# A change to a kernel

A Trainium2 kernel in raw Bass. Each change is traced through the code before it is run; then its result is given, and at the end why.

## The inputs

From the reference program:

~~~python
D_MODEL = 1024
BATCH = 1
SEQ = 512
DEPTH = 2
DEC_BATCH = 8
DEC_SEQ = 1
PAST_LEN = 4096
PAGE_SIZE = 128
GLA_HEADS = 4
GLA_DK = 48
GLA_DV = 96
GLA_LOWRANK = 16
GLA_TAU = 16.0
RET_HEADS = 4
RET_DK = 48
RET_DV = 96
ROPE_BASE = 10000.0
HGRN_HEADS = 4
HGRN_DK = 64
HGRN_DV = 64
MIX_WIDTH = GLA_HEADS * GLA_DV + RET_HEADS * RET_DV + HGRN_HEADS * HGRN_DV
IN_SIZES = (GLA_HEADS * GLA_DK, GLA_HEADS * GLA_DK, GLA_HEADS * GLA_DV, GLA_HEADS * GLA_DV, GLA_LOWRANK,
            RET_HEADS * RET_DK, RET_HEADS * RET_DK, RET_HEADS * RET_DV, RET_HEADS * RET_DV,
            HGRN_HEADS * HGRN_DK, HGRN_HEADS * HGRN_DK, HGRN_HEADS * HGRN_DV, HGRN_HEADS * HGRN_DV)
N_IN = sum(IN_SIZES)
CHUNK = 64
PEER_HEADS = 8
PEER_DQ = 256
N_KEYS = 128
N_EXPERTS = N_KEYS * N_KEYS
PEER_TOPK = 16
PEER_BLOCK = 128
PLE_DIM = 256
ALPHA = (2 * DEPTH) ** 0.25
BETA = (8 * DEPTH) ** -0.25
NORM_EPS = 1e-5
kernel_name = 'hymba_gla_retnet_hgrn2_peer_step'
~~~

The reference program's inputs, by name, type and shape:

~~~text
x_prompt: float32 [1, 512, 1024]
x_sample: float32 [8, 1, 1024]
p_prompt: float32 [2, 1, 512, 256]
p_sample: float32 [2, 8, 1, 256]
state_gla: float32 [2, 8, 4, 48, 96]
state_ret: float32 [2, 8, 4, 48, 96]
state_hgrn: float32 [2, 8, 4, 64, 64]
w_in: float32 [2, 1024, 3344]
gla_w_gate: float32 [2, 16, 192]
gla_b_gate: float32 [2, 192]
gla_norm: float32 [2, 4, 96]
ret_norm: float32 [2, 4, 96]
hgrn_lb_logits: float32 [2, 256]
hgrn_norm: float32 [2, 4, 64]
w_out: float32 [2, 1024, 1024]
ln1_g: float32 [2, 1024]
ln1_b: float32 [2, 1024]
ln2_g: float32 [2, 1024]
ln2_b: float32 [2, 1024]
peer_w_q: float32 [2, 1024, 2048]
peer_subkeys: float32 [2, 8, 2, 128, 128]
peer_u: float32 [2, 16384, 1024]
peer_v: float32 [2, 16384, 1024]
ple_proj: float32 [2, 256, 1024]
ple_gate: float32 [2, 1024, 1024]
~~~

## The kernel

This version passes the check below. Parts that the changes do not touch are left out, as marked.

~~~python
import concourse.bass as bass
from concourse import mybir
from contextlib import ExitStack
D, T, NP, NS = 1024, 520, 512, 8
KT = D // 128
HP, HT = 256, 264
CH = 16
NC = HP // CH
CT = 128 // CH
DEPTH = 2
ALPHA = (2 * DEPTH) ** 0.25
EPS = 1e-5
PH, TOPK, NKEY = 8, 16, 128
SLOTS = PH * TOPK
NEXP = NKEY * NKEY
STEPS4 = 4
WID = [128, 128, 128, 128, 8]
# ... lines 18 to 24 stand in the diff
VCOL = [0, 192, 768, 896, 384, 576]
SEQ = [4, 5, 0, 1, 2, 3]
STEPS = [[0, 1], [2, 3], [4, 5, 6, 7], [8, 9, 10, 11], [12, 13, 14, 15], []]
HEADS = {4: [4, 5], 5: [6, 7], 0: [0, 1], 1: [2, 3], 2: [8], 3: [9]}
ORDER = [s for f in SEQ for s in HEADS[f]]
# ... lines 30 to 37 left out
CONSTS = {}
_at = 0
for _n, _w in (("ident", 128), ("perm", 128), ("onesg", 96), ("onesh", 128), ("dmat", 512), ("cos", 520),
               ("sin", 520), ("chunkmask", HT), ("mask16", 8), ("causal", 256), ("rqdec", 256),
# ... lines 42 to 51 left out
ROWS = []
FIRST = {}
STEP_AT = []
for _s in range(STEPS4):
    STEP_AT.append(len(ROWS))
    for _l in range(2):
        FIRST[2 * _s + _l] = len(ROWS)
        ROWS += [("b", 2 * _s + _l, j) for j in range(SLOTS)]
        if _l == 0 and _s % 2:
            FIRST["s", _s // 2] = len(ROWS)
            ROWS += [("s", _s // 2, t) for t in range(NS)]
# ... lines 63 to 68 stand in the diff
         3: ("e3", 1, 1, [2, 4]), 4: ("e4", 1, 1, [3])}
BEFORE = [[], [0], [1], [2]]
MIXED = [1, 2, 3, None]
AFTER = [[], [], [], [3]]
# ... lines 73 to 94 left out
def gate_no(e, c, n):
    tiles = EMBED[e][3]
    return 4 * (X_NO[e, tiles[0]] - 1) + c * len(tiles) + tiles.index(n)
# ... lines 98 to 102 left out
def mixer_stages(s):
# ... lines 104 to 110 left out
    for i, f in enumerate(SEQ):
# ... lines 112 to 118 left out
        before = HEADS[SEQ[i - 1]] if i else []
        out += [(("c", s, h), 3.6 * w) for h in before + (HEADS[f] if i == 5 else [])]
# ... lines 121 to 138 left out
def _spread(stages, first, last):
    total = sum(w for _, w in stages)
# ... lines 141 to 144 left out
for _key, _ in mixer_stages(0):
# ... lines 146 to 150 left out
for _s in range(STEPS4):
# ... lines 152 to 154 left out
    _lead = LAG + 1 if BEFORE[_s] else 30
    _spread(_own, STEP_AT[_s] + _lead, STEP_AT[_s] + (196 if MIXED[_s] is not None else 70))
    for _e in AFTER[_s]:
        _spread(embedding_stages(_e), FIRST[2 * _s + 1] + LAG + 3, FIRST[2 * _s + 1] + 100)
SEARCH = {}
def _searches(g, ticks):
    for i in range(PH * 4):
        SEARCH.setdefault(ticks[i], []).append((g, i // 4, i % 4))
SEARCHED_FIRST = 2
for _i in range((PH - SEARCHED_FIRST) * 4):
    SEARCH.setdefault(6 + _i, []).append((0, SEARCHED_FIRST + _i // 4, _i % 4))
for _s in range(STEPS4):
    _a = STEP_AT[_s] + (30 if _s == 0 else 0)
    _searches(2 * _s + 1, [_a + i * (1 if _s == 0 else 2) for i in range(PH * 4)])
    if _s + 1 < STEPS4:
        _last = STEP_AT[_s + 1] - 4
        _ticks, _t = [], 0
        for _i in range(PH * 4):
            _from = TICK["s", _s + 1, _i // 8] + 2
            _t = max(_t + 1, _from)
            _ticks.append(max(_t, _last - (PH * 4 - _i) * 2))
        for _i in range(PH * 4 - 2, -1, -1):
# ... lines 177 to 179 left out
for _L in range(DEPTH):
    _a = STEP_AT[2 * _L + 1] + 66
# ... lines 182 to 184 left out
_order = [x for t in sorted(SEARCH) for x in SEARCH[t]]
assert all(x[-1] == 0 or y[:-1] + (y[-1] + 1,) == x for y, x in zip(_order, _order[1:]))
_blocks = [x for x in _order if x[0] != "s"]
assert _blocks == sorted(_blocks)
for _s in range(3):
    assert max(t for t in SEARCH if (2 * _s + 1, 7, 3) in SEARCH[t]) <= TICK["b", _s + 1, 0]
# ... lines 191 to 197 stand in the diff
    fp32, i32, u32 = mybir.dt.float32, mybir.dt.int32, mybir.dt.uint32
    ALU = mybir.AluOpType
    ACT = mybir.ActivationFunctionType
    AX = mybir.AxisListType
    ctx = ExitStack()
    with ctx:
        def sb(name, *shape, dt=fp32):
            return ctx.enter_context(nc.sbuf_tensor(name, list(shape), dt))
        X = sb("X", 128, 5, D)
        XT = sb("XT", 128, KT, HT)
        C = sb("C", 128, NCONST)
        WR = sb("WR", 128, SLOTW, WSLOT)
        SM = sb("SM", 128, NSMALL)
        LB = sb("LB", 128, 16)
        ST = sb("ST", 128, 5, 16)
# ... lines 213 to 219 stand in the diff
                n *= d
            v = R[:, at:at + n]
            if len(dims) == 1:
                return v
            names = "abcde"[:len(dims)]
            return v.rearrange(f"p ({' '.join(names)}) -> p {' '.join(names)}",
                               **{names[i]: dims[i] for i in range(1, len(dims))})
        Z = view(0, 16, HT)
        OT = view(4224, 10, HT)
        V = view(6864, 3, D)
        P = view(9936, 2, 4, NC, CH)
# ... lines 231 to 245 stand in the diff
        RS = sb("RS", 128, HT)
        DEC = sb("DEC", 128, 4, NC + NS)
# ... lines 248 to 255 stand in the diff
        BEST = sb("BEST", 128, TOPK)
        CI = sb("CI", 128, TOPK, dt=u32)
        CAB = sb("CAB", 128, 2, TOPK, dt=u32)
        ABF = sb("ABF", 128, 2, TOPK)
# ... lines 260 to 267 stand in the diff
        EFS = sb("EFS", 128, 2, TOPK)
        GQ = sb("GQ", 128, 2, TOPK)
        SQS = sb("SQS", 128, 2, 2)
        IDXS = sb("IDXS", 128, NS, dt=i32)
# ... lines 272 to 277 left out
        DB = [ctx.enter_context(nc.psum_tensor(f"D{i}", [128, 512], fp32)) for i in range(2)]
        SCP = ctx.enter_context(nc.psum_tensor("SCP", [128, 512], fp32))
        Y = ctx.enter_context(nc.psum_tensor("Y", [128, D], fp32))
        BANKS = {"A": A, "D": DB}
        SCSUM = SCP[SCROWS, 0:HP].rearrange("p (c j) -> p c j", j=CH)
        SCB = sb("SCB", 128, 2, CH, 2)
        sems = {n: ctx.enter_context(nc.semaphore(n)) for n in SIGNALS + DMASIGNALS}
# ... lines 285 to 288 left out
        v_fetched = [ctx.enter_context(nc.semaphore(f"v_fetched{i}")) for i in range(RV)]
        s_stored = [ctx.enter_context(nc.semaphore(f"s_stored{i}")) for i in range(2)]
        block = ctx.enter_context(nc.Block())
        def const(name, rows=128):
            at, n = CONSTS[name]
            return C[0:rows, at:at + n]
        ident = const("ident")
        iota16 = const("iota")
        JOB, COUNT = {}, {"A": 0, "D": 0}
# ... lines 298 to 338 left out
        def _(pe):
# ... lines 340 to 356 left out
            def turn(kind, s, n, at, rings):
                w = WID[n]
                for kg in range(2):
                    b = bank(rings[kg], kind, s, n, kg)
                    for k in range(4):
                        last = nc.tensor.transpose(b[:, k * w:(k + 1) * w],
                                                   X[0:w, n, (4 * kg + k) * 128:(4 * kg + k + 1) * 128],
                                                   ident[0:w, 0:w])
                    done(last, kind, s, n, kg)
            def mixer(s):
# ... lines 367 to 396 left out
                for i in range(4):
# ... lines 398 to 408 left out
                    for r in ROTATED[i]:
                        wait_emptied(pe, "z", s, FEATURES.index(("rq0", "rq1", "rk0", "rk1")[r]))
# ... lines 411 to 413 left out
                def score_step(step):
# ... lines 415 to 419 left out
                    at, _ = CONSTS["headsel"]
# ... lines 421 to 426 left out
                def mean_squares(hd):
                    rows = 96 if hd < 8 else 128
                    pe.wait_ge(sems["sq_ready"], 10 * s + ORDER.index(hd) + 1)
# ... lines 430 to 432 left out
                for i, f in enumerate(SEQ):
                    q, k = (8 + f, 4 + f) if f < 4 else (8 + f, 10 + f)
                    before = heads_before(i)
# ... lines 436 to 509 left out
                    if hf:
                        wait_emptied(pe, "dls", s, f, 1)
                        for h in range(2):
                            _, r0, rows = oplace(f, h)
# ... lines 514 to 536 left out
                    for h in range(2):
# ... lines 538 to 541 left out
                        _, r0, rows = oplace(f, h)
# ... lines 543 to 545 left out
                        for n in range(2):
                            chunks = [c for c in range(128 // step) if n or c or hf]
                            last = nc.tensor.matmul(b[r0:r0 + rows, n * 128:(n + 1) * 128], V[:, n, vcols(f, h)],
                                                    SCT[:, h, n, :], start=True, stop=not chunks)
                            for c in chunks:
                                g = n * (128 // step) + c
                                if g == 0:
                                    state = CAR[r, f, 0:rows]
                                else:
                                    state = S[r, g - 1, 0:rows] if f < 4 else SR[r, g - 1, 0:rows]
                                cols = slice(g * step, (g + 1) * step)
                                last = nc.tensor.matmul(b[r0:r0 + rows, cols], state, Z[r, q, cols],
# ... lines 558 to 566 left out
                for c in range(4):
                    yield "mix", s, c
                    wt = weights("wout", s, c).rearrange("p (s n) -> p s n", s=10)
                    for n, l in zip(tiles, range(3)):
                        b = bank("D", "mix", s, c, n)
                        for hd in EARLY + LATE:
# ... lines 573 to 576 left out
                            rows = 96 if hd < 8 else 128
                            last = nc.tensor.matmul(b[0:WID[n], 0:256], OT[0:rows, hd, l * 128:l * 128 + WID[n]],
                                                    wt[0:rows, hd, :], start=(hd == EARLY[0]), stop=(hd == LATE[-1]))
# ... lines 580 to 583 left out
                for l, n in enumerate(tiles):
# ... lines 585 to 587 left out
                for c in range(4):
# ... lines 589 to 607 left out
                    if hf:
                        b = bank("A", "s", s, c, 2)
                        for j in range(4):
                            r0 = 32 * ((2 * c + j // 2) % 4)
                            last = nc.tensor.matmul(b[r0:r0 + NS, (j % 2) * 128:(j % 2 + 1) * 128],
                                                    QT[:, (4 * c + j) % 8, HP:HT], sub[:, j, :],
# ... lines 614 to 616 left out
            def embedding(e):
# ... lines 618 to 624 left out
                for c in range(4):
                    for n in tiles:
                        yield "pg", e, c, n
                        l, w = TILES[EMBED[e][2]].index(n), WID[n]
# ... lines 629 to 640 left out
                        b = bank("D", "pp", e, c, n)
                        for k in range(2):
                            last = nc.tensor.matmul(b[0:w, 0:256], PT[:, k, l * 128:l * 128 + w], wp[:, k, :],
                                                    start=(k == 0), stop=(k == 1))
                        done(last, "pp", e, c, n)
# ... lines 646 to 658 stand in the diff
                    scaled, rows, end = WS8[:, j, :], NS, NS
                pe.wait_ge(v_fetched[v % RV], 16 * (v // RV + 1))
                for half in range(2):
                    c = slice(half * 512, (half + 1) * 512)
                    last = nc.tensor.matmul(Y[0:rows, c], scaled, GV[:, v % RV, c], start=(j == 0),
                                            stop=(j == end - 1))
                last.then_inc(sems["v_used"], 1)
# ... lines 666 to 668 left out
            for t in range(NTICK):
                if t < NROW and ROWS[t][0] == "s":
                    j = ROWS[t][2]
                    for half in range(2):
                        b = bank("D", "xb", ROWS[t][1], j, half)
                        done(nc.tensor.matmul(b[:, :], ident[0:NS, j:j + 1].to_broadcast([NS, 128]),
                                              X[0:NS, 4, half * 512:(half + 1) * 512],
                                              start=True, stop=True), "xb", ROWS[t][1], j, half)
                for L in range(DEPTH):
                    if t == SAMPLE_TURN[L]:
                        pe.wait_ge(sems["sample_known"], L + 1)
                        b = bank("D", "et", L)
                        for what, at in ((EFS, 0), (GQ, NS)):
                            for hq in range(4):
                                r = slice(32 * hq, 32 * hq + NS)
                                last = nc.tensor.matmul(b[32 * hq:32 * hq + 32, at:at + NS],
                                                        what[r, :, :].rearrange("p g k -> p (g k)"), ident[r, r],
                                                        start=True, stop=True)
                        done(last, "et", L)
                if t >= LAG:
                    accumulate(t - LAG)
# ... lines 690 to 693 left out
        def _(sp):
            sp.dma_start(C[:, :], consts).then_inc(sems["consts_loaded"], 16)
            sp.dma_start(X[:, 0:4, :], x_in[0:NP].rearrange("(n p) d -> p n d", p=128)) \
                .then_inc(sems["consts_loaded"], 16)
            sp.dma_start(X[0:NS, 4, :], x_in[NP:T]).then_inc(sems["consts_loaded"], 16)
# ... lines 699 to 705 left out
            def norm(L, which):
                for j in range(2):
                    sp.dma_start(LNP[:, j, :], lnp[L, 2 * which + j:2 * which + j + 1, :].to_broadcast([128, D])) \
# ... lines 709 to 754 left out
            def norm_of_embedding(e, after):
                _, L, hf, _ = EMBED[e]
                sp.wait_ge(sems["x1_ready"], X1_NO[after, TILES[after % 2][-1]])
                norm(L, 1)
                sp.dma_start(PT[:, :, 0:WIDTH[hf]], ptab[L, :, :, hf * HP:hf * HP + WIDTH[hf]]) \
                    .then_inc(sems["pt_loaded"], 16)
            def outputs(e):
                for n in EMBED[e][3]:
                    sp.wait_ge(sems["sg_used"], embedded(e, n))
                    w = WID[n]
                    sp.dma_start(y_out[n * 128:n * 128 + w], X[0:w, n, :]).then_inc(sems["y_stored"], 16)
# ... lines 766 to 776 left out
            sp.dma_start(PT[:, :, :], ptab[1, :, :, HP:T]).then_inc(sems["pt_loaded"], 16)
# ... lines 778 to 787 left out
        def _(pool):
            def mixer(s):
                hf = s % 2
                w = WIDTH[hf]
                def differences(step):
# ... lines 793 to 796 left out
                    b = Z[:, f, 0:HP].rearrange("p (c i) -> p c i", i=CH)
# ... lines 798 to 803 left out
                def squares(hd):
                    rows, t = 96 if hd < 8 else 128, ORDER.index(hd)
# ... lines 806 to 809 left out
                    nc.gpsimd.tensor_tensor(roots(hd)[0:rows, 0:w], OT[0:rows, hd, 0:w], OT[0:rows, hd, 0:w],
                                            ALU.mult).then_inc(sems["sq_ready"], 1)
                def gated(hd):
                    rows = 96 if hd < 8 else 128
                    pool.wait_ge(sems["on_scaled"], 10 * s + ORDER.index(hd) + 1)
                    wait_emptied(pool, "g", s, hd)
                    nc.gpsimd.tensor_tensor(OT[0:rows, hd, 0:w], OT[0:rows, hd, 0:w], Z[0:rows, ZGATE[hd], 0:w],
                                            ALU.mult).then_inc(sems["on_ready"], 1)
# ... lines 818 to 849 left out
                    squares(hd)
                for hd in HEADS[SEQ[-1]]:
                    gated(hd)
            def embedding(e):
# ... lines 854 to 860 stand in the diff
                kind, g, j = ROWS[i]
                if kind == "b" and j % TOPK == 0:
                    pool.wait_ge(sems["idx_ready"], PH * g + j // TOPK + 1)
                if kind == "s" and j == 0:
                    pool.wait_ge(sems["sample_idx"], g + 1)
                if i >= RU:
# ... lines 867 to 874 stand in the diff
            work.run(-1)
            for t in range(-max(RU, RV), NTICK):
                if t >= 0:
                    work.run(t - 1)
                if 0 <= t + RU < NROW:
                    fetch_u(t + RU)
                if 0 <= t + RV - LAG < NROW:
                    fetch_v(t + RV - LAG)
            work.run()
        @block.scalar
        def _(act):
            def emptied(ins, *name):
                ins.then_inc(free[JOB[name][0]], 1)
            def from_turn(kind, s, n, l, kg):
                w = WID[n]
                b = wait_full(act, kind, s, n, kg)
                emptied(nc.scalar.activation(XT[:, 4 * kg:4 * kg + 4, l * 128:l * 128 + w],
                                             b[:, 0:4 * w].rearrange("p (k t) -> p k t", k=4), ACT.Copy),
                        kind, s, n, kg)
            def rstd(no, n):
# ... lines 895 to 898 left out
                nc.scalar.activation(ST[0:w, n, 15:16], ST[0:w, n, 14:15], ACT.Exp, scale=-0.5) \
                    .then_inc(sems["rstd_ready"], 1)
            def mixer(s):
                L, hf = divmod(s, 2)
                w, tiles = WIDTH[hf], TILES[hf]
                for l, n in enumerate(tiles):
                    yield "xt", s, l
                    from_turn("xt", s, n, l, 0)
                for m, name in enumerate(FEATURES):
# ... lines 908 to 912 left out
                    if name == "glr":
                        emptied(nc.scalar.activation(T1[0:16, 0, 0:w], b[0:16, 0:w], ACT.Copy), "z", s, m)
                    else:
                        emptied(nc.scalar.activation(Z[:, ZSLOT[name], 0:w], b[:, 0:w], ACT.Copy,
                                                     scale=48 ** -0.5 if name[:2] == "gq" else 1.0), "z", s, m)
                def value(i, l):
                    wd = WID[tiles[l]]
                    b = wait_full(act, "v", s, i, l)
                    emptied(nc.scalar.activation(V[0:wd, l, i * 256:(i + 1) * 256], b[0:wd, 0:256], ACT.Copy),
                            "v", s, i, l)
                for i in range(4):
                    for l in range(len(tiles)):
                        yield "v", s, i, l
                        if l == 0 and i == 0:
                            act.drain()
                            nc.scalar.activation(Z[:, 6:8, 0:w], Z[:, 2:4, 0:w], ACT.Sigmoid, scale=-1.0)
                            nc.scalar.activation(Z[:, 10:12, 0:w], Z[:, 10:12, 0:w], ACT.Silu) \
                                .then_inc(sems["sigm_ready"], 1)
                        if l == 0 and i == 1:
                            act.wait_ge(sems["abs_ready"], s + 1)
                            nc.scalar.activation(T1[:, :, 0:w], T1[:, :, 0:w], ACT.Exp, scale=-1.0)
# ... lines 934 to 936 left out
                        if l == 0 and i == 2:
                            act.wait_ge(sems["hdiff_ready"], s + 1)
                            nc.scalar.activation(T1[:, 0:2, 0:w], T1[:, 0:2, 0:w], ACT.Exp, scale=-1.0)
# ... lines 940 to 942 left out
                        if l == 0 and i == 3:
                            act.wait_ge(sems["b_ready"], s + 1)
                            if hf:
                                nc.scalar.activation(DEC[:, :, NC:NC + NS], Z[:, 0:4, HP:HT], ACT.Exp)
                            nc.scalar.activation(DEC[:, :, 0:NC],
                                                 Z[:, 0:4, 0:HP].rearrange("p f (c i) -> p f c i", i=CH)[:, :, :, CH - 1],
# ... lines 949 to 955 left out
                def head_norms(heads):
                    for hd in heads:
                        rows, r = 96 if hd < 8 else 128, roots(hd)
                        b = wait_full(act, "ms", s, hd)
                        emptied(nc.scalar.activation(r[0:rows, 0:w], b[0:rows, 0:w], ACT.Ln,
                                                     bias=const("eps", rows)), "ms", s, hd)
                    act.drain()
                    for hd in heads:
                        rows, r = 96 if hd < 8 else 128, roots(hd)
                        nc.scalar.activation(r[0:rows, 0:w], r[0:rows, 0:w], ACT.Exp, scale=-0.5) \
                            .then_inc(sems["rms_ready"], 1)
                def output(kind, f, h):
                    c0, c1 = (HP, HT) if kind == "os" else (0, HP)
                    at, r0, rows = oplace(f, h)
                    b = wait_full(act, kind, s, f, h)
                    emptied(nc.scalar.activation(OT[r0:r0 + rows, at, c0:c1], b[r0:r0 + rows, 0:c1 - c0], ACT.Copy),
                            kind, s, f, h)
                yield "rot", s, 3
                pexp(0)
                if s:
                    act.wait_ge(sems["top_read"], PH * (2 * s - 1))
                for i, f in enumerate(SEQ):
# ... lines 978 to 981 left out
                    if f < 4:
                        act.wait_ge(sems["ek_ready"], 4 * s + f + 1)
                        nc.scalar.activation(SCT, SCT, ACT.Exp).then_inc(sems["eq_ready"], 1)
# ... lines 985 to 988 left out
                    if f < 4:
                        for n in range(2):
                            for half in range(2):
                                b = wait_full(act, "dl", s, f, n, half)
                                emptied(nc.scalar.activation(
                                    S[:, n * CT + 4 * half:n * CT + 4 * half + 4, 0:DV[f]],
                                    b[:, 0:384].rearrange("p (c v) -> p c v", c=4)[:, :, 0:DV[f]],
                                    ACT.Copy), "dl", s, f, n, half)
                    else:
                        b = wait_full(act, "rdl", s, f)
                        emptied(nc.scalar.activation(SR, b[:, 0:192].rearrange("p (c v) -> p c v", c=2),
                                                     ACT.Copy), "rdl", s, f)
# ... lines 1001 to 1005 left out
                    if 1 <= i < 5:
# ... lines 1007 to 1010 left out
                        elif s:
                            wait_full(act, "turn", s - 1, 3)
                        nc.scalar.activation(SCCOPY, SCP[SCROWS, 0:HP], ACT.Copy).then_inc(sems["sc_copied"], 1)
# ... lines 1014 to 1019 left out
                    for hd in gates_in(i):
                        yield "c", s, hd
                        rows = 96 if hd < 8 else 128
                        b = wait_full(act, "g", s, hd)
                        emptied(nc.scalar.activation(Z[0:rows, ZGATE[hd], 0:w], b[0:rows, 0:w], ACT.Silu),
# ... lines 1025 to 1034 left out
                for l, n in enumerate(tiles):
                    yield "ln1", s, l
                    rstd(LN_NO["m", s, n], n)
                for l, n in enumerate(tiles):
                    yield "x1t", s, l
                    from_turn("x1t", s, n, l, 0)
                for c in range(4):
                    for m in range(4 * c, 4 * c + 4):
                        yield "q", s, m
                        b = wait_full(act, "q", s, m)
                        emptied(nc.scalar.activation(QT[:, m % 8, 0:w], b[:, 0:w], ACT.Copy), "q", s, m)
                    yield "s", s, c
                    for l in range(2):
                        b = wait_full(act, "s", s, c, l)
                        emptied(nc.scalar.activation(SC[l][:, c * 512:(c + 1) * 512], b[:, :], ACT.Copy),
                                "s", s, c, l)
                    if hf:
                        b = wait_full(act, "s", s, c, 2)
                        for hh in range(2):
                            r = slice(32 * ((2 * c + hh) % 4), 32 * ((2 * c + hh) % 4) + NS)
                            last = nc.scalar.activation(SCS[r, c // 2, :], b[r, 0:256], ACT.Copy)
                        emptied(last, "s", s, c, 2)
            def embedding(e):
# ... lines 1058 to 1061 left out
                for n in tiles:
                    yield "x2t", e, n
                    for kg in range(2):
                        from_turn("x2t", e, n, TILES[EMBED[e][2]].index(n), kg)
                for c in range(4):
                    for n in tiles:
# ... lines 1068 to 1070 left out
                        b = wait_full(act, "pg", e, c, n)
                        if no >= 2:
                            act.wait_ge(sems["sg_used"], no - 1)
                        emptied(nc.scalar.activation(SG[0:w, no % 2, :], b[0:w, 0:256], ACT.Sigmoid),
# ... lines 1075 to 1088 stand in the diff
                        if what[3] == 3:
                            L, grp = what[1:3]
                            act.wait_ge(sems["sample_found"], 2 * L + grp + 1)
                            nc.scalar.activation(GQ[:, grp, :], GQ[:, grp, :], ACT.Exp) \
                                .then_inc(sems["sample_gate"], 1)
                    elif what[2] == 3:
# ... lines 1095 to 1101 stand in the diff
                    kind, g, j = ROWS[t - 1]
                    if kind == "b" and j % TOPK == TOPK - 1:
                        act.wait_ge(sems["u_used"], t)
                        c = slice(j + 1 - TOPK, j + 1)
                        nc.scalar.activation(WGT[:, g % 2, c], SCORE[:, g % 2, c], ACT.Gelu) \
                            .then_inc(sems["gelu_ready"], 1)
                    if kind == "s" and j == NS - 1:
                        act.wait_ge(sems["u_used"], t)
# ... lines 1110 to 1115 left out
            for h in range(SEARCHED_FIRST):
                gate(0, h)
            for t in range(NTICK):
                exps(t)
# ... lines 1120 to 1125 stand in the diff
        @block.vector
        def _(dve):
            def emptied(ins, *name):
                ins.then_inc(free[JOB[name][0]], 1)
            def from_turn(kind, s, n, l):
                w = WID[n]
                b = wait_full(dve, kind, s, n, 1)
                emptied(nc.vector.tensor_copy(XT[:, 4:8, l * 128:l * 128 + w],
                                              b[:, 0:4 * w].rearrange("p (k t) -> p k t", k=4)), kind, s, n, 1)
            def statistics(n):
                w = WID[n]
                for j in range(2):
                    nc.vector.bn_stats(ST[0:w, n, 6 * j:6 * j + 6], X[0:w, n, j * 512:(j + 1) * 512])
# ... lines 1139 to 1141 left out
            def normalize(n, no, signal):
                w = WID[n]
                dve.wait_ge(sems["rstd_ready"], no)
                x = X[0:w, n, :]
                nc.vector.tensor_scalar(x, x, ST[0:w, n, 12:13], ST[0:w, n, 15:16], ALU.subtract, ALU.mult)
                dve.drain()
                nc.vector.tensor_tensor(x, x, LNP[0:w, 0, :], ALU.mult)
                dve.drain()
                nc.vector.tensor_tensor(x, x, LNP[0:w, 1, :], ALU.add).then_inc(sems[signal], 1)
            def mixer(s):
                L, hf = divmod(s, 2)
                w, tiles = WIDTH[hf], TILES[hf]
                if hf == 0:
# ... lines 1155 to 1160 left out
                    nc.vector.tensor_scalar(LB[:, 8:10], LB[:, 4:6], -1.0, 1.0, ALU.mult, ALU.add)
# ... lines 1162 to 1164 left out
                for l, n in enumerate(tiles):
# ... lines 1166 to 1168 left out
                for g in range(2):
                    b = wait_full(dve, "ga", s, g)
                    emptied(nc.vector.tensor_scalar(Z[:, g, 0:w], b[:, 0:w], SM[:, g:g + 1], None, ALU.add),
                            "ga", s, g)
                def rotate(r):
                    scale = 1.0 if r < 2 else 48 ** -0.5
                    c = slice(hf * HP, hf * HP + w)
                    z = Z[:, 12 + r, 0:w]
                    b = wait_full(dve, "rot", s, r)
                    emptied(nc.vector.scalar_tensor_tensor(out=ROT[:, 0:w], in0=b[:, 0:w], scalar=scale,
                                                           in1=const("sin")[:, c], op0=ALU.mult, op1=ALU.mult),
                            "rot", s, r)
                    nc.vector.scalar_tensor_tensor(out=z, in0=z, scalar=scale, in1=const("cos")[:, c],
                                                   op0=ALU.mult, op1=ALU.mult)
                    dve.drain()
                    nc.vector.tensor_tensor(z, z, ROT[:, 0:w], ALU.add)
# ... lines 1185 to 1188 left out
                nc.vector.scalar_tensor_tensor(out=T1[:, :, 0:w], in0=Z[:, 0:4, 0:w], scalar=-1.0,
                                               in1=Z[:, 0:4, 0:w], op0=ALU.mult, op1=ALU.max) \
                    .then_inc(sems["abs_ready"], 1)
                for h in range(2):
                    nc.vector.tensor_scalar(Z[:, 6 + h, 0:w], Z[:, 6 + h, 0:w], LB[:, 8 + h:9 + h], None, ALU.mult)
# ... lines 1194 to 1201 left out
                nc.vector.tensor_scalar(Z[:, 0:2, 0:w], Z[:, 0:2, 0:w], 1.0 / 16.0, None, ALU.mult)
                for h in range(2):
                    nc.vector.tensor_scalar(Z[:, 2 + h, 0:w], Z[:, 2 + h, 0:w], LB[:, 12 + h:13 + h], None, ALU.add)
# ... lines 1205 to 1208 left out
                nc.vector.scalar_tensor_tensor(out=T1[:, 0:2, 0:w], in0=T1[:, 0:2, 0:w], scalar=-1.0,
                                               in1=T1[:, 0:2, 0:w], op0=ALU.mult, op1=ALU.max) \
# ... lines 1211 to 1215 left out
                for h in range(2):
                    nc.vector.scalar_tensor_tensor(out=Z[:, 2 + h, 0:w], in0=Z[:, 2 + h, 0:w],
                                                   scalar=LB[:, 10 + h:11 + h], in1=T2[:, h, 0:w],
                                                   op0=ALU.max, op1=ALU.add)
# ... lines 1220 to 1293 left out
                def states(i, f):
# ... lines 1295 to 1302 left out
                    for c in range(0 if hf else 1, count):
                        end = FIN[:, i % 2, 0:v] if hf else CAR[:, f, 0:v]
# ... lines 1305 to 1312 left out
                def head_norm(hd):
                    rows = 96 if hd < 8 else 128
                    o = OT[0:rows, hd, 0:w]
                    dve.wait_ge(sems["rms_ready"], 10 * s + ORDER.index(hd) + 1)
# ... lines 1317 to 1322 left out
                for i, f in enumerate(SEQ):
# ... lines 1324 to 1356 left out
                    if f < 4:
                        dve.wait_ge(sems["eq_ready"], 4 * s + f + 1)
                        nc.vector.tensor_tensor(q, q, qx, ALU.mult)
                        nc.vector.tensor_tensor(k, k, kx, ALU.mult).then_inc(sems["kq_ready"], 1)
# ... lines 1361 to 1397 left out
                for c in range(4):
                    yield "mix", s, c
                    for n in tiles:
                        wd, cc = WID[n], slice(c * 256, (c + 1) * 256)
                        b = wait_full(dve, "mix", s, c, n)
                        emptied(nc.vector.scalar_tensor_tensor(out=X[0:wd, n, cc], in0=X[0:wd, n, cc], scalar=ALPHA,
                                                               in1=b[0:wd, 0:256], op0=ALU.mult, op1=ALU.add),
                                "mix", s, c, n)
                dve.drain()
                for l, n in enumerate(tiles):
                    yield "ln1", s, l
                    statistics(n)
                for l, n in enumerate(tiles):
# ... lines 1411 to 1415 left out
            def embedding(e):
# ... lines 1417 to 1426 left out
                for c in range(4):
                    for n in tiles:
# ... lines 1429 to 1434 left out
                        emptied(nc.vector.tensor_tensor(sg, sg, b[0:w, 0:256], ALU.mult), "pp", e, c, n)
                        dve.drain()
                        nc.vector.tensor_tensor(X[0:w, n, cc], X[0:w, n, cc], sg, ALU.add) \
# ... lines 1438 to 1450 left out
            def top(src, part, gates, place):
                if part < 2:
                    c = slice(part * 8, part * 8 + 8)
                    return best8([src[:, k * NKEY:(k + 1) * NKEY] for k in range(2)], [VV[:, k, c] for k in range(2)],
                                 [II[:, k, c] for k in range(2)], part == 0)
                if part == 2:
                    dve.drain()
                    nc.vector.tensor_copy(IF[:, :, :], II[:, :, :])
                    nc.vector.tensor_tensor(CAND[:, :, :], VV[:, 0, :].unsqueeze(2).to_broadcast([128, 16, 16]),
                                            VV[:, 1, :].unsqueeze(1).to_broadcast([128, 16, 16]), ALU.add)
                    cand = CAND[:, :, :].rearrange("p a b -> p (a b)")
                    for c in (slice(0, 8), slice(8, 16)):
                        last = best8([cand], [BEST[:, c]], [CI[:, c]], c.start == 0)
                    return last
                dve.drain()
                nc.vector.tensor_scalar(gates, BEST[:, :], BEST[:, 0:1], None, ALU.subtract)
                nc.vector.tensor_single_scalar(CAB[:, 0], CI[:, :], 4, ALU.logical_shift_right)
                nc.vector.tensor_single_scalar(CAB[:, 1], CI[:, :], 15, ALU.bitwise_and)
                dve.drain()
                nc.vector.tensor_copy(ABF[:, :, :], CAB[:, :, :])
                dve.drain()
                for k in range(2):
                    nc.vector.tensor_tensor(EQT[:, k], ABF[:, k].unsqueeze(2).to_broadcast([128, 16, 16]),
                                            iota16.unsqueeze(1).to_broadcast([128, 16, 16]), ALU.is_equal)
                dve.drain()
                for k in range(2):
                    nc.vector.tensor_tensor(EQT[:, k], EQT[:, k],
                                            IF[:, k, :].unsqueeze(1).to_broadcast([128, 16, 16]), ALU.mult)
                dve.drain()
                nc.vector.tensor_reduce(SEL[:, :, :], EQT[:, :, :, :], AX.X, ALU.add)
                dve.drain()
                nc.vector.scalar_tensor_tensor(out=EF[:, :], in0=SEL[:, 0], scalar=float(NKEY), in1=SEL[:, 1],
                                               op0=ALU.mult, op1=ALU.add)
                dve.drain()
                out, base = place
                return nc.vector.tensor_scalar(out, EF[:, :], float(base), None, ALU.add)
            def search(g, h, part):
# ... lines 1488 to 1495 stand in the diff
                    last.then_inc(sems["idx_ready"], 1)
            def search_samples(L, grp, part):
                if part == 0:
                    wait_emptied(dve, "s", 2 * L + 1, 2 * grp + 1, 2)
                last = top(SCS[:, grp, :], part, GQ[:, grp, :], (EFS[:, grp, :], L * NEXP))
                if part == 3:
                    last.then_inc(sems["sample_found"], 1)
            def sample_weights(L):
                dve.wait_ge(sems["sample_gate"], 2 * L + 2)
                nc.vector.tensor_reduce(SQS[:, 0, :], GQ[:, :, :], AX.X, ALU.add)
# ... lines 1506 to 1508 left out
                nc.vector.tensor_tensor(GQ[:, :, :], GQ[:, :, :], SQS[:, 1, :].unsqueeze(2).to_broadcast([128, 2, TOPK]),
                                        ALU.mult).then_inc(sems["sample_known"], 1)
            def sample_turned(L):
                b = wait_full(dve, "et", L)
                nc.vector.tensor_copy(IDXS[:, :], b[:, 0:NS]).then_inc(sems["sample_idx"], 1)
                emptied(nc.vector.tensor_copy(GATES[:, :], b[:, NS:2 * NS]), "et", L)
            def dot(t):
                kind, g, j = ROWS[t]
                u = GU[:, t % RU, :]
                dve.wait_ge(u_fetched[t % RU], 16 * (t // RU + 1))
                if kind == "b":
                    nc.vector.scalar_tensor_tensor(out=u, in0=u, scalar=1.0, in1=X[:, tile_of(g), :], op0=ALU.mult,
                                                   op1=ALU.mult, accum_out=SCORE[:, g % 2, j:j + 1]) \
                        .then_inc(sems["u_used"], 1)
                    return
                for half in range(2):
                    b = wait_full(dve, "xb", g, j, half)
                    uh = u[:, half * 512:(half + 1) * 512]
                    emptied(nc.vector.scalar_tensor_tensor(out=uh, in0=uh, scalar=1.0, in1=b[:, :], op0=ALU.mult,
                                                           op1=ALU.mult, accum_out=SSH[:, half, j:j + 1]),
                            "xb", g, j, half)
                dve.drain()
                nc.vector.tensor_tensor(SSC[:, j:j + 1], SSH[:, 0, j:j + 1], SSH[:, 1, j:j + 1], ALU.add) \
                    .then_inc(sems["u_used"], 1)
            def weigh(t):
                if not 3 <= t < NROW + 3:
                    return
# ... lines 1536 to 1542 stand in the diff
                    dve.drain()
                    nc.vector.reciprocal(SUM[:, 1:2], SUM[:, 0:1])
                    dve.drain()
                    dve.wait_ge(sems["gelu_ready"], no)
                    nc.vector.scalar_tensor_tensor(out=wgt, in0=gates, scalar=SUM[:, 1:2], in1=wgt, op0=ALU.mult,
                                                   op1=ALU.mult).then_inc(sems["w_ready"], 1)
                if kind == "s" and j == NS - 1:
                    dve.wait_ge(sems["sample_gelu"], g + 1)
                    nc.vector.tensor_tensor(WS[:, :], WS[:, :], GATES[:, :], ALU.mult)
                    dve.drain()
# ... lines 1553 to 1564 stand in the diff
            dve.wait_ge(sems["consts_loaded"], 64)
            nc.vector.tensor_tensor(LB[:, 4:6], LB[:, 0:2], LB[:, 2:4], ALU.max)
            dve.drain()
            nc.vector.tensor_tensor(LB[:, 0:2], LB[:, 0:2], LB[:, 4:6], ALU.subtract)
            nc.vector.tensor_tensor(LB[:, 2:4], LB[:, 2:4], LB[:, 4:6], ALU.subtract).then_inc(sems["small_init"], 1)
            dve.wait_ge(sems["small_init"], 2)
            nc.vector.tensor_tensor(LB[:, 4:6], LB[:, 0:2], LB[:, 2:4], ALU.add)
# ... lines 1572 to 1574 left out
            nc.vector.tensor_tensor(LB[:, 14:16], LB[:, 2:4], LB[:, 6:8], ALU.mult)
            nc.vector.memset(LB[:, 4:6], 0.0)
            nc.vector.memset(SCS[:, :, :], 0.0)
            nc.vector.memset(FIN[:, :, :], 0.0)
            work = Paced(beside(mixer, embedding))
            work.run(-1)
            for h in range(SEARCHED_FIRST):
# ... lines 1582 to 1587 stand in the diff
                    add_experts(t - LAG)
                for what in SEARCH.get(t, []):
                    if what[0] == "s":
                        search_samples(*what[1:])
# ... lines 1592 to 1602 left out
def kernel(x_prompt, x_sample, p_prompt, p_sample, state_gla, state_ret, state_hgrn,
# ... lines 1604 to 1609 left out
    cols = {n: np.zeros((128, w), f32) for n, (_, w) in CONSTS.items()}
    p = np.arange(128)
    cols["ident"][:] = np.eye(128)
# ... lines 1613 to 1615 left out
    cols["mask16"][:] = p[:, None] // CH == np.arange(CT)
# ... lines 1617 to 1621 left out
    cols["chunkmask"][:] = (t[:HT] < HP) & (t[:HT] % CH != 0)
# ... lines 1623 to 1633 left out
    for h in range(4):
        f, rows = h // 2, slice(64 * (h % 2), 64 * (h % 2) + 64)
        dist = i[None, :] - i[:, None]
        cols["dmat"][:, h * 128:(h + 1) * 128] = np.where(dist >= 0, np.exp(gamma[h] * np.maximum(dist, 0)), 0)
        cols["rqdec"][rows, f * 128:(f + 1) * 128] = np.exp(gamma[h] * (i + 1))
        cols["rkdec"][rows, f * 128:(f + 1) * 128] = np.exp(gamma[h] * (127 - i))
        cols["g128"][rows, f] = np.exp(gamma[h] * 128)
        cols["gam"][rows, f] = np.exp(gamma[h])
# ... lines 1642 to 1645 left out
    def pairs(at, width, f):
        out = np.zeros((DEPTH, D, 128), f32)
# ... lines 1648 to 1651 left out
    def wide(at, width, count):
        out = np.zeros((DEPTH, D, 128), f32)
# ... lines 1654 to 1660 left out
    feat = np.concatenate([tiles[n] for n in FEATURES] + [np.zeros((DEPTH, D, 128), f32)], axis=2)
# ... lines 1662 to 1724 left out
~~~

## The check

Each version is built for the chip and then run in the instruction-level simulator with its race detector on. The run must end, and the outputs must be finite and agree with the reference within bounds. A version can fail by a data race, a semaphore race, a deadlock, NaN or inf, wrong values, a read of memory that it has not written, or a refusal by the build. The simulator fills memory that was never written with NaN and refuses most reads of bytes that still belong to an earlier tile.

## Change 1, to the kernel above

~~~diff
--- before.py
+++ after.py
@@ -18,7 +18,7 @@
 TILES = [[0, 1], [2, 3, 4]]
 WIDTH = [HP, HT]
 RU, RV = 5, 5
-NDIAG = 8
+NDIAG = 6
 LAG = 24
 AHEAD = 4
 DV = [96, 96, 64, 64, 96, 96]
@@ -63,6 +63,20 @@
 NROW = len(ROWS)
 STEP_AT.append(NROW)
 NTICK = NROW + LAG
+TAIL = NROW - LAG
+def by_vector(v):
+    kind, _, j = ROWS[v]
+    if kind == "s" or not 4 <= j < SLOTS - 1:
+        return False
+    return j % 4 == 2 if v < STEP_AT[3] else v >= TAIL and j % 2 == 0
+VEC = [by_vector(v) for v in range(NROW)]
+VEC_NO = [sum(VEC[:v + 1]) for v in range(NROW)]
+PE_NO = [v + 1 - VEC_NO[v] for v in range(NROW)]
+DIAGONALS = [v for v in range(NROW) if ROWS[v][0] == "b" and not VEC[v]]
+DIAG_NO = {v: k for k, v in enumerate(DIAGONALS)}
+SHARED = sorted({ROWS[v][1] for v in range(NROW) if VEC[v]})
+def groups_before(v):
+    return len({r[:2] for r in ROWS[:v]})
 def tile_of(g):
     return (g // 2 % 2) * 2 + g % 2
 EMBED = {0: ("e0", 0, 0, [0, 1]), 1: ("e1", 0, 1, [2, 3, 4]), 2: ("e2", 1, 0, [0, 1]),
@@ -191,7 +205,7 @@
 SIGNALS = """sigm_ready abs_ready log1p_ready hdiff_ready hlog_ready b_ready dec_ready eq_ready ek_ready kq_ready
 diff_ready min_ready pexp_ready p_ready p_used sc_copied sct_ready km_ready s_ready z_ready sq_ready
 rms_ready on_scaled on_ready mv_ready rstd_ready x1_ready x2_ready sg_used lb_ready small_init
-u_used v_used idx_ready top_read gate_ready gelu_ready w_ready diag_ready y_read
+u_used v_used v_added sum_begun idx_ready top_read gate_ready gelu_ready w_ready diag_ready y_read
 sample_found sample_gate sample_known sample_idx sample_gelu sample_w""".split()
 DMASIGNALS = "consts_loaded small_loaded lnp_loaded pt_loaded ss_loaded ss_stored y_stored".split()
 def build(nc, x_in, wstream, ptab, small, lnp, lblog, st_in, consts, utab, vtab, y_out, st_p, st_s):
@@ -213,7 +227,8 @@
         GU = sb("GU", 128, RU, D)
         GV = sb("GV", 128, RV, D)
         DIAG = sb("DIAG", 128, NDIAG, 128)
-        R = sb("R", 128, 17560)
+        YS = sb("YS", 128, D)
+        R = sb("R", 128, 17296)
         def view(at, *dims):
             n = 1
             for d in dims:
@@ -231,15 +246,15 @@
         S = view(11984, NC, 96)
         T1 = view(9936, 4, HT)
         T2 = view(10992, 4, HT)
-        ROT = view(13520, HT)
-        KM = view(13784, 2, CT, 128)
-        KMS = view(15832, NS, 128)
-        SCT = view(16856, 2, 2, 128)
-        SR = view(17368, 2, 96)
+        ROT = view(12100, HT)
+        KM = view(13520, 2, CT, 128)
+        KMS = view(15568, NS, 128)
+        SCT = view(16592, 2, 2, 128)
+        SR = view(17104, 2, 96)
         SCROWS = slice(64, 64 + 2 * CH)
-        SCCOPY = R[SCROWS, 15832:15832 + HP]
+        SCCOPY = R[SCROWS, 15568:15568 + HP]
         QT = view(0, 8, HT)
-        SC = [view(4224, 2 * PH * NKEY), view(13784, 2 * PH * NKEY)]
+        SC = [view(4224, 2 * PH * NKEY), view(13520, 2 * PH * NKEY)]
         LNP = view(6864, 2, D)
         PT = view(9936, 2, HT)
         SS = sb("SS", 128, NS, 96)
@@ -248,8 +263,8 @@
         CAR = sb("CAR", 128, 6, 96)
         FIN = sb("FIN", 128, 2, 96)
         SG = sb("SG", 128, 2, 256)
-        CAND = sb("CAND", 128, TOPK, TOPK)
         EQT = sb("EQT", 128, 2, TOPK, TOPK)
+        CAND = EQT[:, 0]
         VV = sb("VV", 128, 2, TOPK)
         II = sb("II", 128, 2, TOPK, dt=u32)
         IF = sb("IF", 128, 2, TOPK)
@@ -260,8 +275,8 @@
         SEL = sb("SEL", 128, 2, TOPK)
         EF = sb("EF", 128, TOPK)
         SUM = sb("SUM", 128, 2)
-        IDX = sb("IDX", 128, 4, SLOTS, dt=i32)
-        GATE = sb("GATE", 128, 4, SLOTS)
+        IDX = sb("IDX", 128, 3, SLOTS, dt=i32)
+        GATE = sb("GATE", 128, 3, SLOTS)
         SCORE = sb("SCORE", 128, 2, SLOTS)
         WGT = sb("WGT", 128, 2, SLOTS)
         SCS = sb("SCS", 128, 2, 2 * NKEY)
@@ -646,13 +661,13 @@
                     last_use(("pg", e, c), "pp", e, c, tiles[-1])
             def accumulate(v):
                 kind, g, j = ROWS[v]
-                if j == 0:
-                    before = len({r[:2] for r in ROWS[:v]})
-                    if before:
-                        pe.wait_ge(sems["y_read"], before)
+                if VEC[v]:
+                    return
+                if j == 0 and v:
+                    pe.wait_ge(sems["y_read"], groups_before(v))
                 if kind == "b":
-                    pe.wait_ge(sems["diag_ready"], v + 1 - sum(r[0] == "s" for r in ROWS[:v]))
-                    scaled, rows, end = DIAG[:, v % NDIAG, :], 128, SLOTS
+                    pe.wait_ge(sems["diag_ready"], DIAG_NO[v] + 1)
+                    scaled, rows, end = DIAG[:, DIAG_NO[v] % NDIAG, :], 128, SLOTS
                 else:
                     if j == 0:
                         pe.wait_ge(sems["sample_w"], g + 1)
@@ -854,7 +869,7 @@
                 yield from ()
             def fetch(ring, table, fetched, places, i):
                 kind, g, j = ROWS[i]
-                idx = IDX[:, g % 4, j:j + 1] if kind == "b" else IDXS[:, j:j + 1]
+                idx = IDX[:, g % 3, j:j + 1] if kind == "b" else IDXS[:, j:j + 1]
                 pool.indirect_dma_start(ring[:, i % places, :], None, table,
                                         bass.IndirectOffsetOnAxis(ap=idx, axis=0)).then_inc(fetched[i % places], 16)
             def fetch_u(i):
@@ -867,8 +882,10 @@
                     pool.wait_ge(sems["u_used"], i - RU + 1)
                 fetch(GU, utab, u_fetched, RU, i)
             def fetch_v(i):
-                if i >= RV:
-                    pool.wait_ge(sems["v_used"], i - RV + 1)
+                if i >= RV and VEC[i - RV]:
+                    pool.wait_ge(sems["v_added"], VEC_NO[i - RV])
+                elif i >= RV:
+                    pool.wait_ge(sems["v_used"], PE_NO[i - RV])
                 fetch(GV, vtab, v_fetched, RV, i)
             pool.wait_ge(sems["consts_loaded"], 64)
             work = Paced(beside(mixer, embedding))
@@ -1075,14 +1092,25 @@
                                 "pg", e, c, n)
             def diagonal(v):
                 kind, g, j = ROWS[v]
-                if kind == "s":
+                if v not in DIAG_NO:
                     return
                 if j % TOPK == 0:
                     act.wait_ge(sems["w_ready"], PH * g + j // TOPK + 1)
-                if v >= NDIAG:
-                    act.wait_ge(sems["v_used"], v - NDIAG + 1)
-                nc.scalar.activation(DIAG[:, v % NDIAG, :], ident, ACT.Copy, scale=WGT[:, g % 2, j:j + 1]) \
+                k = DIAG_NO[v]
+                if k >= NDIAG:
+                    act.wait_ge(sems["v_used"], PE_NO[DIAGONALS[k - NDIAG]])
+                nc.scalar.activation(DIAG[:, k % NDIAG, :], ident, ACT.Copy, scale=WGT[:, g % 2, j:j + 1]) \
                     .then_inc(sems["diag_ready"], 1)
+            def begin_sum(t):
+                if t < LAG + 1 or t - LAG - 1 >= NROW:
+                    return
+                v = t - LAG - 1
+                kind, g, j = ROWS[v]
+                if kind == "b" and j == 0 and g in SHARED:
+                    if v:
+                        act.wait_ge(sems["y_read"], groups_before(v))
+                    nc.scalar.activation(YS[:, :], X[:, tile_of(g), :], ACT.Copy, scale=ALPHA) \
+                        .then_inc(sems["sum_begun"], 1)
             def exps(t):
                 for what in SEARCH.get(t - 1, []):
                     if what[0] == "s":
@@ -1095,7 +1123,7 @@
                         gate(what[0], what[1])
             def gate(g, h):
                 act.wait_ge(sems["idx_ready"], PH * g + h + 1)
-                p = GATE[:, g % 4, h * TOPK:(h + 1) * TOPK]
+                p = GATE[:, g % 3, h * TOPK:(h + 1) * TOPK]
                 nc.scalar.activation(p, p, ACT.Exp).then_inc(sems["gate_ready"], 1)
             def gelus(t):
                 if 1 <= t <= NROW:
@@ -1120,6 +1148,7 @@
                 gelus(t)
                 if 0 <= t + AHEAD - LAG < NROW:
                     diagonal(t + AHEAD - LAG)
+                begin_sum(t)
                 work.run(t)
             work.run()
             Paced(embedding(4)).run()
@@ -1488,8 +1517,8 @@
                 if part == 0:
                     wait_emptied(dve, "s", g // 2, h // 2, g % 2)
                 c = slice(h * TOPK, (h + 1) * TOPK)
-                last = top(SC[g % 2][:, h * 2 * NKEY:(h + 1) * 2 * NKEY], part, GATE[:, g % 4, c],
-                           (IDX[:, g % 4, c], g // 4 * NEXP))
+                last = top(SC[g % 2][:, h * 2 * NKEY:(h + 1) * 2 * NKEY], part, GATE[:, g % 3, c],
+                           (IDX[:, g % 3, c], g // 4 * NEXP))
                 if part == 1:
                     last.then_inc(sems["top_read"], 1)
                 if part == 3:
@@ -1536,7 +1565,7 @@
                 kind, g, j = ROWS[t - 3]
                 if kind == "b" and j % TOPK == TOPK - 1:
                     c = slice(j + 1 - TOPK, j + 1)
-                    gates, wgt = GATE[:, g % 4, c], WGT[:, g % 2, c]
+                    gates, wgt = GATE[:, g % 3, c], WGT[:, g % 2, c]
                     no = PH * g + j // TOPK + 1
                     dve.wait_ge(sems["gate_ready"], no)
                     nc.vector.tensor_reduce(SUM[:, 0:1], gates, AX.X, ALU.add)
@@ -1553,12 +1582,23 @@
                     nc.vector.tensor_tensor(WS8[:, :, :], WS[:, :].unsqueeze(2).to_broadcast([128, NS, NS]),
                                             const("eye8").rearrange("p (a b) -> p a b", a=8), ALU.mult) \
                         .then_inc(sems["sample_w"], 1)
+            def add_row(v):
+                _, g, j = ROWS[v]
+                dve.wait_ge(sems["sum_begun"], SHARED.index(g) + 1)
+                dve.wait_ge(v_fetched[v % RV], 16 * (v // RV + 1))
+                dve.drain()
+                nc.vector.scalar_tensor_tensor(out=YS[:, :], in0=GV[:, v % RV, :], scalar=WGT[:, g % 2, j:j + 1],
+                                               in1=YS[:, :], op0=ALU.mult, op1=ALU.add).then_inc(sems["v_added"], 1)
             def add_experts(v):
                 kind, g, j = ROWS[v]
                 if j != (SLOTS if kind == "b" else NS) - 1:
                     return
                 x = X[:, tile_of(g), :] if kind == "b" else X[0:NS, 4, :]
-                dve.wait_ge(sems["v_used"], v + 1)
+                dve.wait_ge(sems["v_used"], PE_NO[v])
+                if kind == "b" and g in SHARED:
+                    dve.drain()
+                    nc.vector.tensor_tensor(x, YS[:, :], Y[:, :], ALU.add).then_inc(sems["y_read"], 1)
+                    return
                 nc.vector.scalar_tensor_tensor(out=x, in0=x, scalar=ALPHA,
                                                in1=Y[:, :] if kind == "b" else Y[0:NS, :], op0=ALU.mult, op1=ALU.add) \
                     .then_inc(sems["y_read"], 1)
@@ -1582,6 +1622,8 @@
                 for part in range(4):
                     search(0, h, part)
             for t in range(NTICK):
+                if t > LAG and VEC[t - LAG - 1]:
+                    add_row(t - LAG - 1)
                 if t < NROW:
                     dot(t)
                 if t >= LAG:
~~~

### Trace

1. Hunks, in order.
- `NDIAG` goes from 8 to 6.
- New tables: `TAIL`, `VEC`, `VEC_NO`, `PE_NO`, `DIAGONALS`, `DIAG_NO`, `SHARED` and `groups_before`.
- New semaphores: `v_added` and `sum_begun`.
- `YS` is added, and `R` shrinks to 17296.
- `ROT`, `KM`, `KMS`, `SCT`, `SR`, `SCCOPY` and `SC[1]` move.
- `CAND` becomes `EQT[:, 0]`.
- `IDX` and `GATE` get three slots, used in `fetch`, `gate`, `search` and `weigh`.
- PE `accumulate` skips VEC rows and waits by `DIAG_NO`.
- Pool `fetch_v` waits on `v_added` or `v_used`.
- ACT `diagonal` is renumbered, and `begin_sum` is new.
- DVE gets `add_row` and a shared form of `add_experts`.

2. Row numbers. Steps hold 256, 264, 256 and 264 rows, so `STEP_AT` is 0, 256, 520, 776 and `NROW` is 1040.
- In step 3, block 6 has rows 776..903, the samples 904..911, and block 7 rows 912..1039.
- `TAIL` = 1016, and `NTICK` = 1064.
- Before row 776, VEC holds for j = 6, 10, ..., 126.
- From row 1016 it holds for even j in block 7: j = 104, 106, ..., 126.
- `SHARED` = [0,1,2,3,4,5,7].

3. Space. `R` gives back 264*4 = 1056 bytes, `DIAG` 1024, `CAND` 1024, `IDX` 512 and `GATE` 512, in all 4128. `YS` takes 4096. The total falls by 32 bytes.

4. Views.
- `KM` is 13520+2048 = 15568, `KMS` ends at 16592, `SCT` at 17104 and `SR` at 17296, which is exactly the size of `R`. `SC[1]` covers exactly `KM`.
- `ROT` is 12100..12364, above the end of `T2` (12048) and of `P` (11984), but inside `S` (11984..13520).
- Could `S` of the previous half still be read while `ROT` is written? DVE passed `wait_full(dve, "mix", s, c, n)` of that half. Matmuls complete in program order and the state matmuls precede mix, so those reads are over.
- Could ACT write `S` before `ROT` is read? Its "dl" copies concern f < 4, after the rotated blocks 4 and 5. The linking waits are partly in left-out lines; the printed order shows no conflict.

5. `CAND` over `EQT`. Part 2 writes and consumes `CAND`. Part 3 starts with `dve.drain()` and writes `EQT` only after more drains. The next part 2 comes after the drain behind `tensor_reduce(SEL...)`. The assert on `_order` keeps parts consecutive, so two searches cannot mix. Closed.

6. Three slots. Block 3 takes block 0's slot from tick 256. Block 0's last V row, 127, was awaited by DVE in `add_experts` at tick 151, through `dve.wait_ge(sems["v_used"], PE_NO[v])`; PE had waited on `v_fetched` for its rows, and `add_row` for the VEC ones. Block 4 takes block 1's slot late in step 1, after tick 279. Closed by those waits.

7. PE counts. Row 0 needs no `y_read`. Row 128 waits for 1 group. j = 0 and j = 127 are never VEC, so `start` and `stop` both still occur. PE adds one to `v_used` for every row that is not VEC, samples included, which agrees with `PE_NO`. Diagonals count only block rows that are not VEC, so `DIAG_NO[v] + 1` agrees with the ACT increments.

8. `YS`. For block 0, `begin_sum` runs at tick 25 and the first `add_row` (v = 6) at tick 31, waiting `sum_begun` >= 1. For block 7 the index is 6, so it waits for 7, the seventh ACT increment. A new ACT write of `YS` follows `y_read`, which DVE raises after reading the old sum. The X read is before DVE's write of x, since `add_row` waited on `sum_begun`. Operands are SBUF, plus one PSUM input in the final add, which is legal. A drain separates successive read-modify-writes. Closed.

9. V ring. `fetch_v(i)` waits for the one reader of slot i-5: `v_added` at `VEC_NO`, or `v_used` at `PE_NO`. For i = 11 it waits `v_added` >= 1, from row 6. Data ordering closes.
- Can it hang? Pool issues `fetch_v(v)` in tick v+19, having run work up to v+18. `add_row(v-5)` sits at the start of DVE tick v+20, behind DVE's mixer work of tick v+19 if DVE runs it as ACT does. If that work needs Pool work of the same tick, the two block each other.
- DVE's `work.run` call and the Pool yields are left out, so this stays open, as a possible deadlock only.

10. ACT `diagonal`. The first line is now `if v not in DIAG_NO: return`, and only then `if j % TOPK == 0: act.wait_ge(sems["w_ready"], ...)`. Is a row with j % 16 == 0 ever VEC?
- Before row 776 the condition is j % 4 == 2, so never.
- In the tail, even j includes j = 112, which is row 1024. 1024 >= 1016, 4 <= 112 < 127, and 112 is even, so `VEC[1024]` is true. The wait `w_ready` >= 8*7+7+1 = 64 is never issued.

11. What reads those weights? ACT writes the gelu of `WGT[:, 1, 112:128]` in tick 1040. DVE rewrites the same slice in `weigh` at tick 1042 (`out=wgt`, then `w_ready` becomes 64). ACT reads `WGT[:, 1, 113:114]` as `scale` in `diagonal(1025)` at tick 1045. Its last wait on `w_ready` was for 63, at row 1008.

12. Does another wait order them?
- Diagonals before 1025 are 1023, 1021, 1019, 1017, 1015 and 1014, so k-6 is row 1014. ACT waits `v_used` for row 1014.
- PE's row 1014 needs its diagonal and its fetch, and that fetch waited for row 1009. Neither depends on DVE's tick 1042.
- Even row 1033, waiting on row 1021, reaches only `add_row(1016)`, which is in DVE tick 1041, before `weigh(1042)`.
- `begin_sum` for block 7 ran at tick 937. `embedding(3)` is spread to at most tick 1012, and embedding 4 comes after the loop.
- `gelus` past tick 1040 has no row. The ACT `gelu_ready` increment orders gelu before DVE, not DVE before the later ACT read.
- DVE's own `add_row` reads of the slice are on the same queue after `weigh`, with a drain.

So the DVE write and the ACT read of column 113 have no edge between them. The Trainium skill's architecture overview says engines run in parallel and synchronize only through semaphores, so the tick numbers give no order.

13. Weighing. The missing wait follows from the tables on every schedule: eight diagonals, rows 1025 to 1039, read weights that another engine may still be writing. The values may happen to be right in time, but a race detector should report the pair. The hang of step 9 depends on left-out lines and would come earlier if real, so it is the second candidate. The forecast is a data race on `WGT`.

Verdict before the run: it fails with a data race (chance of passing: 5 in 100).

### Result

The version deadlocked.

~~~text
DeadlockException: Deadlock detected!
simulate(): machine quiescent with 7 timeline(s) still parked — deadlock:
  Core 0: ACT waits for PE, PE waits for PL, PL waits for DVE, DVE waits for ACT.
  Core 0: ACT is stuck at I-19673 (Activation, kernel.py:977): A_full (Sem155) is 188 and must be >= 189. PE I-2704 (Matmult, kernel.py:446) would add 1, but comes 1 instruction after I-2703, where PE is stuck; 311 more instructions would add to it.
  Core 0: PE is stuck at I-2703 (EventSemaphore, just before kernel.py:446): sq_ready (Sem120) is 19 and must be >= 20. PL I-11264 (TensorTensor, kernel.py:825) would add 1, but comes 3 instructions after I-11260, where PL is stuck; 20 more instructions would add to it.
  Core 0: PL is stuck at I-11260 (RegisterMove, just before kernel.py:873): v_added (Sem133) is 26 and must be >= 27. DVE I-24745 (TensorScalarPtr, kernel.py:1590) would add 1, but comes 3 instructions after I-24741, where DVE is stuck; 171 more instructions would add to it.
  Core 0: DVE is stuck at I-24741 (TensorScalarPtr, kernel.py:1346): rms_ready (Sem121) is 19 and must be >= 20. ACT I-19675 (Activation, kernel.py:982) would add 1, but comes 3 instructions after I-19673, where ACT is stuck; 20 more instructions would add to it.
  Core 0: SP is stuck at I-9702 (DMACopy, kernel.py:720): D_full (Sem156) is 81 and must be >= 84. PE I-2726 (Matmult, kernel.py:593) would add 1, but comes 18 instructions after I-2703, where PE is stuck; 184 more instructions would add to it.
~~~

## Trying a fix

Step 9's deadlock: v_added 27 means row 110. Pool waits in `fetch_v(115)`, tick 134; `add_row(110)` is at DVE tick 135, behind mixer work awaiting Pool's tick-134 squares. Adding one tick earlier keeps the ring and LAG. Steps 10 to 12's missing w_ready wait is mended too.

~~~diff
--- before.py
+++ after.py
@@ -1093,8 +1093,8 @@
             def diagonal(v):
                 kind, g, j = ROWS[v]
+                if kind == "b" and j % TOPK == 0:
+                    act.wait_ge(sems["w_ready"], PH * g + j // TOPK + 1)
                 if v not in DIAG_NO:
                     return
-                if j % TOPK == 0:
-                    act.wait_ge(sems["w_ready"], PH * g + j // TOPK + 1)
                 k = DIAG_NO[v]
                 if k >= NDIAG:
@@ -1623,6 +1623,6 @@
                     search(0, h, part)
             for t in range(NTICK):
-                if t > LAG and VEC[t - LAG - 1]:
-                    add_row(t - LAG - 1)
+                if t >= LAG and VEC[t - LAG]:
+                    add_row(t - LAG)
                 if t < NROW:
                     dot(t)
~~~

Row t-24 is now added before `dot(t)`, which Pool's `fetch_u(t + RU)` already awaits, so `fetch_v` asks no later DVE point. Its data was issued in Pool tick t-5, its weight is ready, and the first VEC row, j = 6, follows `begin_sum`. Row 1024 now waits for w_ready 64, raised at DVE tick 1042, before ACT tick 1044. No space or count changes. The remaining risk is an overlap of the moved views in left-out lines. Chance of passing: 82 in 100.

The patched version passed the check.

The run confirms both edits together, not on a chip. Adding a tick earlier cures the hang; restoring `w_ready` cures the race of steps 10 to 12, though no run tested that hunk alone. Given up: one tick between a VEC row's fetch and its add. By the same tick order, delaying Pool's fetch by one tick should also serve. "already awaits" fails from Pool tick 1035, since `0 <= t + RU < NROW` ends `fetch_u`. From there the wait still asks only for the start of DVE's own tick t, which follows mixer work up to t-1, and Pool has run its work up to t-1 as well.

## Why change 1 failed

The deciding rule comes from the code and the message: an in-order stream must not wait for an increment that stands behind work for which it has yet to supply its own part. Before the change the fetch waited on `v_used`, which PE's `accumulate` raises one tick earlier than the new add, with no DVE work of that tick needed. A chip would hang as well, since the Trainium skill's page on debugging hangs lists an unsatisfiable set of semaphore waits as a cause.

The trace in hindsight. Step 9 had the right tick arithmetic (v+19 against v+20) and asked the right question, then stopped at "stays open, as a possible deadlock only". It never followed the printed chain: Pool's `squares` raises `sq_ready`, PE's `mean_squares` waits for it, ACT's `head_norms` raises `rms_ready`, and DVE's `head_norm` waits for that. With stages sharing ticks across engines, this makes DVE need same-tick Pool work. Step 13 then ranked the hang second, though it itself said the hang would come earlier.

The missing `w_ready` wait at row 1024 in steps 10 to 12 holds in the code, but the run deadlocked before reaching it. The count of eight in step 13 is too high. Row 1035 waits for row 1023, whose fetch waited for `add_row(1018)` in DVE tick 1043, after `weigh` at 1042. Rows 1025, 1027, 1029, 1031 and 1033 lack an order, five and not eight. In the patched version the wait stands before the VEC test, so row 1024 issues it although it has no diagonal.

To carry over. When a ring's slot is freed by a different engine or one tick later than before, place the wait and the new increment in each engine's per-tick order, and follow the mixer's cross-engine chain for that tick before leaving a hang open.
